# A change to a kernel

A Trainium2 kernel in raw Bass. Each change is traced through the code before it is run; then its result is given, and at the end why.

## The inputs

From the reference program:

~~~python
D_MODEL = 1024
BATCH = 1
SEQ = 1024
DEPTH = 1
SB_HEADS = 8
SB_HEAD_DIM = 64
SB_WIDTH = SB_HEADS * SB_HEAD_DIM
MLA_HEADS = 4
MLA_NOPE_DIM = 128
MLA_ROPE_DIM = 64
MLA_QK_DIM = MLA_NOPE_DIM + MLA_ROPE_DIM
MLA_V_DIM = 128
MLA_Q_RANK = 384
MLA_KV_RANK = 256
MLA_WIDTH = MLA_HEADS * MLA_V_DIM
MIX_WIDTH = SB_WIDTH + MLA_WIDTH
IN_PROJ_WIDTH = 3 * SB_WIDTH + MLA_Q_RANK + MLA_KV_RANK + MLA_ROPE_DIM
D_FF = -(-8 * D_MODEL // (3 * 256)) * 256
N_MOD = 6
BLOCK_Q = 128
ROPE_THETA = 10000.0
EPS = 1e-6
kernel_name = "hymba_sb_mla_adaln_layer"
_drawn_inputs = setup_inputs
def setup_inputs(seed: int = 0) -> dict:
    key = jax.random.key(seed)
    ks = jax.random.split(key, 24)
    f32 = jnp.float32
    def w(k, shape, fan_in):
        return jax.random.normal(k, shape, f32) * (fan_in ** -0.5)
    def gain(k, n):
        return 1.0 + 0.01 * jax.random.normal(k, (DEPTH, n), f32)
    x = jax.random.normal(ks[0], (BATCH, SEQ, D_MODEL), f32)
    c = jax.random.normal(ks[1], (BATCH, D_MODEL), f32)
    offsets = jax.random.randint(ks[2], (BATCH, 1), 0, 512, dtype=jnp.int32)
    positions = offsets + jnp.arange(SEQ, dtype=jnp.int32)[None, :]
    return {
        "x": x,
        "c": c,
        "positions": positions,
        "w_ada": w(ks[3], (DEPTH, D_MODEL, N_MOD * D_MODEL), D_MODEL) * 0.5,
        "b_ada": 0.01 * jax.random.normal(ks[4], (DEPTH, N_MOD * D_MODEL), f32),
        "norm_attn": gain(ks[5], D_MODEL),
        "norm_ffn": gain(ks[6], D_MODEL),
        "w_in": w(ks[7], (DEPTH, D_MODEL, IN_PROJ_WIDTH), D_MODEL),
        "q_a_norm": gain(ks[8], MLA_Q_RANK),
        "w_q_up": w(ks[9], (DEPTH, MLA_Q_RANK, MLA_HEADS * MLA_QK_DIM), MLA_Q_RANK),
        "kv_a_norm": gain(ks[10], MLA_KV_RANK),
        "w_kv_up": w(ks[11], (DEPTH, MLA_KV_RANK, MLA_HEADS * (MLA_NOPE_DIM + MLA_V_DIM)), MLA_KV_RANK),
        "q_norm": gain(ks[12], MLA_QK_DIM),
        "k_nope_norm": gain(ks[13], MLA_NOPE_DIM),
        "k_rope_norm": gain(ks[14], MLA_ROPE_DIM),
        "out_norm_sb": gain(ks[15], SB_WIDTH),
        "out_norm_mla": gain(ks[16], MLA_WIDTH),
        "w_out": w(ks[17], (DEPTH, MIX_WIDTH, D_MODEL), MIX_WIDTH),
        "w_gate": w(ks[18], (DEPTH, D_MODEL, D_FF), D_MODEL),
        "w_up": w(ks[19], (DEPTH, D_MODEL, D_FF), D_MODEL),
        "w_down": w(ks[20], (DEPTH, D_FF, D_MODEL), D_FF),
    }
def setup_inputs(seed=0):
    import zlib
    import numpy as np
    out = dict(_drawn_inputs(seed))
    spreads = {}
    factors = {'b_ada': 3.931,
     'norm_attn': 8.0,
     'norm_ffn': 8.0,
     'q_a_norm': 8.0,
     'kv_a_norm': 8.0,
     'q_norm': 8.0,
     'k_nope_norm': 8.0,
     'k_rope_norm': 8.0,
     'out_norm_sb': 8.0,
     'out_norm_mla': 8.0}
    for name, (base, spread) in spreads.items():
        noise = np.random.default_rng([zlib.crc32(name.encode()), seed]).standard_normal(out[name].shape)
        drawn = base * np.exp(spread * noise) if base else spread * noise
        out[name] = __import__('jax').numpy.asarray(drawn.astype(out[name].dtype))
    for name, factor in factors.items():
        out[name] = (out[name] * factor).astype(out[name].dtype)
    return out
~~~

## The kernel

This version passes the check below. Parts that the changes do not touch are left out, as marked.

~~~python
import numpy as np
from contextlib import ExitStack
import concourse.bass as bass
from concourse import mybir
F32 = mybir.dt.float32
F32R = mybir.dt.float32r
BF16 = mybir.dt.bfloat16
I32 = mybir.dt.int32
ALU = mybir.AluOpType
ACT = mybir.ActivationFunctionType
AX = mybir.AxisListType
P = 128
S = 1024
# ... lines 14 to 17 left out
MH, NOPE, ROPE, VD = 4, 128, 64, 128
# ... lines 19 to 47 left out
        self.eng, self.sem, self.base, self.n, self.at = eng, sem, 0, 0, 0
# ... lines 49 to 56 left out
        self.at = self.base + i * per
# ... lines 58 to 60 left out
        self.at = self.base
ORDER0 = [7, 1, 5, 3, 2, 4, 0, 6]
UNITS = [(e, i) for e in range(2) for i in ORDER0]
NU = len(UNITS)
LAG = 3
NM, NS = MH // 2 * NU, SBH // 2 * NU
# ... lines 67 to 75 left out
def build(nc, xT, cols_d, rows_d, grow_d, pos_d, ada1_d, ada2_d, win_d, qup_d, kvup_d, wout_d, gu_d, down_d, x2_d, t_d, out_d):
    ctx = ExitStack()
    base = 16512
    def at(name, shape, dt, kb):
        return nc.alloc_sbuf_tensor_at(name, shape, dt, offset=base + int(kb * 1024))
# ... lines 81 to 127 left out
    ada2 = at("ada2", [P, 4 * D], F32, 106)
    acc2 = at("acc2", [P, 4 * D], F32, 122)
    sql = [at(f"sql{s}", [P, S], F32, 66 + 4 * s) for s in range(3)]
    diagl = [at("diagl0", [P, NT, P], F32, 138), at("diagl1", [P, NT, P], F32, 78)]
    UQH = at("UQH", [P, 3, MH * QK], F32R, 106)
    UQL = at("UQL", [P, 3, MH * QK], F32R, 115)
    UKH = at("UKH", [P, 2, D], F32R, 124)
    UKL = at("UKL", [P, 2, D], F32R, 132)
    LH = [at(f"LH{s}", [P, 5, P], F32R, 10 + 2.5 * s) for s in range(2)]
    LL = [at(f"LL{s}", [P, 5, P], F32R, 15 + 2.5 * s) for s in range(2)]
    work = [at(f"work{s}", [P, 1408], F32, 20 + 5.5 * s) for s in range(2)]
    ksq = at("ksq", [P, 9 * ROPE], F32, 202)
    rot = [at("rot0", [P, 6, ROPE], F32, 140), at("rot1", [P, 6, ROPE], F32, 206)]
    rope_c = at("rope_c", [P, 5, 2, HALF], F32, 31)
    rope_s = at("rope_s", [P, 5, 2, HALF], F32, 32.25)
    QN = at("QN", [P, MH, S], F32, 142)
    KN = at("KN", [P, MH, S], F32, 158)
    VM = at("VM", [P, NT, MH * VD], F32, 174)
    QRK = at("QRK", [P, 3, S], F32, 190)
# ... lines 147 to 159 stand in the diff
    pairQL = at("pairQL", [P, S], F32R, 110)
    pairKH = at("pairKH", [P, S], F32R, 114)
    pairKL = at("pairKL", [P, S], F32R, 118)
    headQ = [at("headQ0", [P, S], F32R, 26), at("headQ1", [P, S], F32R, 122)]
    headKH = [at("headKH0", [P, S], F32R, 30), at("headKH1", [P, S], F32R, 126)]
    headKL = [at("headKL0", [P, S], F32R, 138), at("headKL1", [P, S], F32R, 130)]
    beta = [at(f"beta{s}", [P, S], F32, 142 + 4 * s) for s in range(2)]
    omb = [at(f"omb{s}", [P, S], F32, 150 + 4 * s) for s in range(2)]
    left = [at(f"left{s}", [P, S + 8], F32, 158 + 4.5 * s) for s in range(2)]
    wT = [at(f"wT{s}", [P, S], F32, 167 + 4 * s) for s in range(2)]
    grow = at("grow", [P, 2, 512], F32, 176)
    o_sb = at("o_sb", [P, SBH * NT, SBD], F32, 190)
    mixH = at("mixH", [P, KD, S], F32R, 82)
    mixL = at("mixL", [P, KD, S], F32R, 114)
    junk = at("junk", [P, 512], F32, 98)
    ostage = [at(f"ostage{s}", [P, 2, 512], F32, 148 + 4 * s) for s in range(2)]
    x2 = at("x2", [P, KD, S], F32, 34)
    sq2 = [at(f"sq2{s}", [P, S], F32, 66 + 4 * s) for s in range(2)]
    sqa = at("sqa", [P, S], F32, 74)
# ... lines 179 to 207 left out
    xres = at("xres", [P, KD, 512], F32, 90)
    yst = at("yst", [P, KD, 512], F32, 106)
    ps = ctx.enter_context(nc.psum_tensor("ps", [P, 8, 512], F32))
    def pair(b, n=S):
        return ps[:, b:b + 2, :].rearrange("p b n -> p (b n)")[:, 0:n]
    names = """small_in pool_const trig_args trig_done silu_c_done x_sq x_add x_turned stat_ms stat_r stat_diag stat_bc silu_zero ada_part acc1_done mod1_mm a1_done
        xr_done h_done hH_done hL_done split_h split_l pe_tile in_evac ada2_in ada_acc mod2_mm mod2_sum low_sq low_add low_mm low_done
        dve lh_done ll_done q_mm kv_mm q_sq k_sq q_ms q_r k_ms q_free kr_free rk_done kv_free k_scaled work_done tr_done
        t_act t_dve vt_mm vt_even vt_odd low_over kr_zero left_one kr_h kr_l
        m_h m_l m_qk m_max m_nm m_exp m_tr m_ta m_tv m_av m_o
        sk_zero s_h s_l s_qk s_nb s_b s_scan s_wd s_tr s_ta s_av s_o
        grow_in o_sq o_ms o_r o_scaled o_mm mix_h mix_l x2_in sqa_zero sqa_done x2_done x2_half half_mm x2_sq x2_spill r2_mm xn2_done h2H_done
        h2L_done h2f_done silu_done t_done x_s x_h x_l g_s g_h g_l g_mm g_s1 g_c g_silu g_t
        d_h d_l th_done tl_done d_tile d_mm xres_in y_done y_out""".split()
    sem = {n: ctx.enter_context(nc.semaphore(n)) for n in names}
    ada1_in = [ctx.enter_context(nc.semaphore(f"ada1_in{k}")) for k in range(KD // 2)]
    xin_in = [ctx.enter_context(nc.semaphore(f"xin_in{k}")) for k in range(4)]
    sraw_in = [ctx.enter_context(nc.semaphore(f"sraw_in{k}")) for k in range(2)]
# ... lines 226 to 231 stand in the diff
    def after(n):
        return n + 1 + PRIME
    def one(ap):
        return ap.rearrange("p o n -> p (o n)")
    def stick_heads(tt):
        return o_sb[:].rearrange("p (h v) n -> p h v n", v=NT)[:, :, ORDER0.index(tt), :]
    def by_heads(ap):
        return ap.rearrange("p (h n) -> p h n", n=SBD)
    def stick_out(i, v):
        if i == SBH // 2 - 1 and v >= NU - OUT_GROUP:
            return 6 + (v + 1) % 2, 0
        return 6 + v // OUT_GROUP % 2, v % OUT_GROUP * SBD
    def stick_copies(tt):
        v = NT + ORDER0.index(tt)
        whole = (SBH // 2 - 1) * NU // OUT_GROUP
        if v < NU - OUT_GROUP:
            return whole + v // OUT_GROUP + 1
        return whole + (NU - OUT_GROUP) // OUT_GROUP + v - (NU - OUT_GROUP) + 1
# ... lines 250 to 264 left out
    def _(sp):
# ... lines 266 to 277 left out
        for g in range(KD // 2):
            sp.dma_start(ada1[:, g], ada1_d[g]).then_inc(ada1_in[g], 16)
        step = 0
        for t0, n in SEGMENTS[:-1]:
            def body(i, t0=t0, step=step):
                for u in range(2):
                    load_raw(t0 + 2 + 2 * i + u, t0 + u, i, one(win_d[bass.ds(t0 + 2 + 2 * i + u, 1)].rearrange("o p n -> p o n")))
                sp.wait_ge(sem["ada_acc"], step + i + 1)
                sp.dma_start(ada2[:], one(ada2_d[bass.ds(step + i, 1)].rearrange("o p n -> p o n"))).then_inc(sem["ada2_in"], 16)
            repeat(sp, n, body)
            step += n
        for k in range(3):
            load_raw(N_IN + k, N_IN + k, 0, qup_d[k])
        for k in range(2):
            load_raw(N_IN + 3 + k, N_IN + 3 + k, 0, kvup_d[k])
        def stack_head(p, e):
            own, other = slice(64 * e, 64 * e + 64), slice(64 - 64 * e, 128 - 64 * e)
            sp.wait_ge(sem["s_h"], 2 * p + 2)
            sp.wait_ge(sem["s_l"], 2 * p + 2)
# ... lines 297 to 302 stand in the diff
        sp.wait_ge(sem["m_av"], after(2 * NU - 1))
        sp.dma_start(grow[:], grow_d).then_inc(sem["grow_in"], 16)
        for p in range(1, SBH // 2):
            for e in range(2):
                sp.wait_ge(sem["s_qk"], after((p - 1) * NU + 8 * e + 7))
                stack_head(p, e)
        sp.dma_start(x2[:], xT.rearrange("j p n -> p j n")).then_inc(sem["x2_in"], 16)
        sp.wait_ge(sem["s_qk"], after((SBH // 2 - 1) * NU + 7))
        for u in range(2):
            load_raw(raw_index(H_OUT) + u, raw_index(H_OUT) + u, 0, wout_d[u])
        with sp.Fori(0, N_OUT // 2 - 1) as i:
            for u in range(2):
                r = raw_index(H_OUT) + 2 + u
                load_raw(r + 2 * i, r, i, one(wout_d[bass.ds(2 + u + 2 * i, 1)].rearrange("o p n -> p o n")))
        for u in range(2):
            r = raw_index(H_GU) + u
            load_raw(r, r, 0, gu_d[u])
        sp.wait_ge(sem["x2_half"], 4)
        sp.dma_start(x2_d.rearrange("j p n -> p j n"), x2[:]).then_inc(sem["x2_spill"], 16)
# ... lines 322 to 369 left out
    def _(pool):
# ... lines 371 to 393 left out
        rsqrt(0, 0)
        pool.wait_ge(sem["hL_done"], KD)
        pool.memset(acc2[:], 0.0).then_inc(sem["ada_acc"], 1)
        for k, (a, b) in enumerate(((0, 1), (0, 2), (1, 2))):
            pool.wait_ge(sem["low_sq"], (2, 3, 5)[k])
            if k:
                pool.wait_ge(sem["low_add"], k)
            nc.gpsimd.tensor_tensor(sql[a][:], sql[a][:], sql[b][:], ALU.add).then_inc(sem["low_add"], 1)
        rsqrt(1, 1)
        rsqrt(2, 2)
        def head_rsqrt(i):
            for u in range(2):
                tt = 2 * i + u
                pool.wait_ge(sem["q_ms"], tt + 1)
                nc.gpsimd.tensor_tensor(rstd[:, u, 0:4], qms[:, u, 0:4], nhalf[:, 0:4], ALU.pow).then_inc(sem["q_r"], 1)
                pool.wait_ge(sem["k_ms"], tt + 1)
                nc.gpsimd.tensor_tensor(rstd[:, u, 4:9], qms[:, u, 4:9], nhalf[:, 0:5], ALU.pow).then_inc(sem["rk_done"], 1)
        repeat(pool, NT // 2, head_rsqrt)
# ... lines 412 to 418 stand in the diff
            o = 64 * (1 - e)
            pool.memset(headKL[e][o:o + 64, :].bitcast(F32), 0.0).then_inc(sem["sk_zero"], 1)
            pool.wait_ge(sem["sk_zero"], e + 1)
        for s in range(2):
            pool.memset(left[s][:, 0:1], 1.0).then_inc(sem["left_one"], 1)
        pool.wait_ge(sem["left_one"], 2)
        for tt in range(NT):
            pool.wait_ge(sem["o_ms"], tt + 1)
            nc.gpsimd.tensor_tensor(ors[:, ORDER0[tt], :], oms[:, ORDER0[tt], :], nhalf[:, 0:2], ALU.pow).then_inc(sem["o_r"], 1)
        pool.wait_ge(sem["mix_l"], NT)
        pool.memset(sqa[:], 0.0).then_inc(sem["sqa_zero"], 1)
        for hf in range(2):
            rsqrt(3 + hf, 3, 4 * hf, 4 * hf + 4)
        for hf in range(2):
            if hf == 0:
                pool.wait_ge(sem["g_mm"], NQ * NSU)
                pool.wait_ge(sem["x2_spill"], 16)
            else:
# ... lines 437 to 443 left out
    def _(act):
        for n in ("in_evac", "lh_done", "q_sq", "k_sq", "kv_free", "k_scaled", "t_act", "m_exp", "m_ta", "s_nb", "s_b", "s_ta", "silu_done"):
            act.sem_inc(sem[n], PRIME)
        A = nc.scalar.activation
        def split(h, par, i):
# ... lines 449 to 451 left out
            A(WH[par % 2][:], raw[r % 2][:], ACT.Copy).then_inc(sem["split_h"], 1)
# ... lines 453 to 470 left out
        def in_tile(t, par, i, dst, last=False):
# ... lines 472 to 474 left out
            A(dst, pair(2 * (par % 2)), ACT.Copy).then_inc(sem["in_evac"], 1)
# ... lines 476 to 502 left out
        def up_split(k):
            r = N_IN + k
            act.wait_ge(raw_in[r % 2], 16 * (r // 2 + 1))
            dst, src = (UQH[:, k, :], raw[r % 2][:, 0:MH * QK]) if k < 3 else (UKH[:, k - 3, :], raw[r % 2][:])
            A(dst, src, ACT.Copy).then_inc(sem["split_h"], 1)
# ... lines 508 to 516 left out
        def low_split(tt, s):
            act.wait_ge(sem["kv_mm"], after(tt - 2))
            A(LH[s][:], lowT[:, 0:5, bass.ds(tt * P, P)], ACT.Copy).then_inc(sem["lh_done"], 1)
        def turn_out(tt):
            act.wait_ge(sem["tr_done"], after(tt))
            A(QN[:, :, bass.ds(tt * P, P)], ps[:, 4, :].rearrange("p (h n) -> p h n", h=MH), ACT.Copy).then_inc(sem["t_act"], 1)
            A(QRK[:, :, bass.ds(tt * P, P)], ps[:, 6, 0:3 * P].rearrange("p (h n) -> p h n", h=3), ACT.Copy).then_inc(sem["t_act"], 1)
        def up_tile(tt, s, first=False, last=False):
            act.wait_ge(sem["q_mm"], after(tt))
            act.wait_ge(sem["tr_done"], after(tt - 2))
            A(work[s][:, 0:MH * QK].rearrange("p (b n) -> p b n", b=2), ps[:, 0:2, 0:384], ACT.Square).then_inc(sem["q_sq"], 1)
# ... lines 528 to 532 left out
            A(ksq[:, 0:512].rearrange("p (h n) -> p h n", h=MH), kv[:, :, 0, :], ACT.Square).then_inc(sem["k_sq"], 1)
            A(ksq[:, 512:576], ps[:, 7, 64:128], ACT.Square).then_inc(sem["k_sq"], 1)
            A(work[s][:, 768:896], kv[:, 0, 0, :], ACT.Copy).then_inc(sem["kv_free"], 1)
            A(work[s][:, 1024:1408].rearrange("p (h n) -> p h n", h=3), kv[:, 1:MH, 0, :], ACT.Copy).then_inc(sem["kv_free"], 1)
            A(one3(VM[:, bass.ds(tt, 1), :]), kv[:, :, 1, :], ACT.Copy).then_inc(sem["kv_free"], 1)
            if not first:
                turn_out(tt - 1)
            act.wait_ge(sem["rk_done"], after(tt))
            act.wait_ge(sem["kv_free"], 3 * tt + 3 + PRIME)
            for h in range(MH):
                o = 768 if h == 0 else 896 + 128 * h
                A(work[s][:, o:o + P], work[s][:, o:o + P], ACT.Copy, scale=rstd[:, s, 4 + h:5 + h]).then_inc(sem["k_scaled"], 1)
        def one3(ap):
            return ap.rearrange("p o (h n) -> p (o h) n", h=MH)
        act.wait_ge(sem["pe_tile"], after(N_IN - 1))
        act.wait_ge(sem["split_l"], N_IN + N_UP)
        low_split(0, 0)
        up_tile(0, 0, first=True)
        def up_pair(i):
            for u in range(2):
                up_tile(1 + 2 * i + u, (1 + u) % 2)
        repeat(act, 3, up_pair)
        up_tile(NT - 1, 1, last=True)
        def values_out(tt):
            act.wait_ge(sem["vt_mm"], tt + 1)
            A(VS[:, tt, :], ps[:, tt, :], ACT.Copy).then_inc(sem["vt_even"], 1)
        def mla_split(p, e, t=slice(0, S)):
# ... lines 560 to 566 stand in the diff
        values_out(0)
        values_out(2)
        act.wait_ge(sem["t_act"], 2 * (NT - 1) + PRIME)
        act.wait_ge(sem["t_dve"], after(NT - 2))
        mla_split(0, 0, slice(0, S - P))
        turn_out(NT - 1)
        act.wait_ge(sem["t_act"], 2 * NT + PRIME)
# ... lines 574 to 583 stand in the diff
            n = G0[v] * P
            A(pmT[v % 2][:, 0:n], ps[:, 4, 0:n], ACT.Copy).then_inc(sem["m_ta"], 1)
        def stick_copy(u, v):
            act.wait_ge(sem["s_tr"], after(u))
            act.wait_ge(sem["s_av"], after(u - 2))
            n = BLOCKS[v] * P
            A(wT[v % 2][:, 0:n], pair(4, n), ACT.Copy).then_inc(sem["s_ta"], 1)
        def stick_q(p):
            if p == 0:
                act.wait_ge(sem["m_qk"], after(NU + 7))
            for e in range(2):
                act.wait_ge(head_in[e], 16 * HEAD_DMAS * p)
            A(pairQH[:], qkT[:, p, :], ACT.Copy).then_inc(sem["s_h"], 1)
        def stick_k(p):
            A(pairKH[:], qkT[:, 4 + p, :], ACT.Copy).then_inc(sem["s_h"], 1)
        def mla_squares(tt):
            A(junk[:], o_mla[:, tt, :], ACT.Square, accum_out=oss[:, tt, 1:2]).then_inc(sem["o_sq"], 1)
        def stick_squares(tt):
            A(by_heads(junk[:]), stick_heads(tt), ACT.Square, accum_out=oss[:, tt, 0:1]).then_inc(sem["o_sq"], 1)
        def mla_step(u):
# ... lines 604 to 611 left out
            if v == SPLIT1:
                mla_split(p, 1)
            if v == SPLIT0:
                if p == 0:
                    mla_split(1, 0)
# ... lines 617 to 650 left out
        for tt in range(3):
            act.wait_ge(sem["s_o"], stick_copies(ORDER0[tt]) + PRIME)
            act.wait_ge(sem["o_sq"], NT + tt)
            stick_squares(ORDER0[tt])
            if tt < 2:
                stick_copy(NS - 2 + tt, NU - 2 + tt)
        for tt in range(3, NT):
            act.wait_ge(sem["s_o"], stick_copies(ORDER0[tt]) + PRIME)
            act.wait_ge(sem["o_sq"], NT + tt)
            stick_squares(ORDER0[tt])
        for tt in range(NT):
# ... lines 662 to 664 left out
            A(mixH[:, :, tt * P:(tt + 1) * P], mix_banks(tt), ACT.Copy).then_inc(sem["mix_h"], 1)
# ... lines 666 to 702 left out
        def sum_high(k, dst, src):
            act.wait_ge(sem["x_s"], k + 1)
            A(dst, src[:], ACT.Copy).then_inc(sem["x_h"], 1)
# ... lines 706 to 712 left out
        def slot_high(u, q):
# ... lines 714 to 717 left out
            A(slH[q][:], operand(u, q), ACT.Copy).then_inc(sem["g_h"], 1)
# ... lines 719 to 725 left out
        A(h2H[:, 0:4, 512:S], tB[:], ACT.Copy).then_inc(sem["x_h"], 1)
        for u in range(NSU):
            for q in range(NQ):
                act.wait_ge(sem["g_mm"], NQ * u + q + 1)
                if q == Q_G1:
                    if u:
                        act.wait_ge(sem["g_c"], 5 * (u - 1) + 1)
                    A(s1[:], ps[:, B_A, :], ACT.Copy).then_inc(sem["g_s1"], 1)
# ... lines 734 to 745 left out
        def down_split(d):
# ... lines 747 to 751 left out
            A(TH[d % 2][:], traw[d % 2][:], ACT.Copy).then_inc(sem["th_done"], 1)
            act.wait_ge(d_in[d % 2], 16 * (d // 2 + 1))
            A(dWH[d % 2][:], draw[d % 2][:], ACT.Copy).then_inc(sem["d_h"], 1)
# ... lines 755 to 757 left out
    def _(dve):
        for n in ("q_free", "kr_free", "work_done", "t_dve", "m_max", "m_nm", "m_tv", "m_o", "s_scan", "s_wd", "s_o", "t_done", "ll_done", "x2_done", "sqa_done"):
            dve.sem_inc(sem[n], PRIME)
        V = nc.vector
# ... lines 762 to 775 left out
        ch(V.tensor_scalar(turns[:], turns[:], magic, None, ALU.subtract))
# ... lines 777 to 791 left out
        def wsplit(h, par):
            r = raw_index(par)
            dve.wait_ge(sem["split_h"], h + (r - par) + 1)
            V.tensor_tensor(WL[par % 2][:], raw[r % 2][:], WH[par % 2][:], ALU.subtract).then_inc(sem["split_l"], 1)
# ... lines 796 to 811 left out
        for hf in range(2):
            t = slice(4 * hf, 4 * hf + 4)
            V.tensor_tensor(diag1[:, t, :], ident[:].unsqueeze(1).broadcast_to([P, 4, P]), rms[:, 0, t].unsqueeze(2).broadcast_to([P, 4, P]), ALU.mult).then_inc(sem["stat_diag"], 1)
        wsplit(1, 1)
        def scale_shift(g):
            dve.wait_ge(sem["mod1_mm"], g + 1)
            j = slice(2 * g, 2 * g + 2)
# ... lines 819 to 824 left out
        def h_low(j):
            dve.wait_ge(sem["hH_done"], j + 1)
            dve.wait_ge(sem["h_done"], j + 1)
            V.tensor_tensor(hL[:, j, :], x_in[:, j, :], hH[:, j, :], ALU.subtract).then_inc(sem["hL_done"], 1)
# ... lines 829 to 858 left out
        for k, (b, n) in enumerate(((6, QR), (4, KVR))):
# ... lines 860 to 874 left out
        def up_split(k):
            r = N_IN + k
            dve.wait_ge(sem["split_h"], r + 1)
            if k < 3:
                V.tensor_tensor(UQL[:, k, :], raw[r % 2][:, 0:MH * QK], UQH[:, k, :], ALU.subtract).then_inc(sem["split_l"], 1)
            else:
                V.tensor_tensor(UKL[:, k - 3, :], raw[r % 2][:], UKH[:, k - 3, :], ALU.subtract).then_inc(sem["split_l"], 1)
# ... lines 882 to 894 left out
        def low_split(tt, s):
            dve.wait_ge(sem["lh_done"], after(tt))
            V.tensor_tensor(LL[s][:], lowT[:, 0:5, bass.ds(tt * P, P)], LH[s][:], ALU.subtract).then_inc(sem["ll_done"], 1)
        def turn_out(tt):
            dve.wait_ge(sem["tr_done"], after(tt))
            V.tensor_scalar(KN[:, :, bass.ds(tt * P, P)], ps[:, 5, :].rearrange("p (h n) -> p h n", h=MH), cols[:, C_KN:C_KN + 1], None, ALU.mult).then_inc(sem["t_dve"], 1)
        def up_tile(tt, s, first=False, last=False):
            w = work[s]
            dve.wait_ge(sem["q_sq"], after(tt))
            ch(V.reduce_sum(ssq[:, s, 0:4], w[:, 0:MH * QK].rearrange("p (h n) -> p h n", h=MH), axis=AX.X))
# ... lines 905 to 909 left out
            for h in range(MH):
# ... lines 911 to 914 left out
            ch(V.reduce_sum(ssq[:, s, 4:8], ksq[:, 0:512].rearrange("p (h n) -> p h n", h=MH), axis=AX.X))
# ... lines 916 to 930 left out
            ch.sync()
            ch(V.tensor_tensor(rot[s][:, 0:5, 0:HALF], rope_c[:, :, 0, :], rope_s[:, :, 1, :], ALU.subtract))
            ch(V.tensor_tensor(rot[s][:, 0:5, HALF:ROPE], rope_c[:, :, 1, :], rope_s[:, :, 0, :], ALU.add))
            ch.sync()
            V.tensor_copy(rot[s][:, 5, :], rot[s][:, 4, :]).then_inc(sem["work_done"], 1)
        dve.wait_ge(sem["trig_done"], 1)
        dve.wait_ge(sem["pe_tile"], after(N_IN - 1))
        low_split(0, 0)
        up_tile(0, 0, first=True)
        def up_pair(i):
            for u in range(2):
                up_tile(1 + 2 * i + u, (1 + u) % 2)
        UPC = 9
        with dve.Fori(0, 3) as i:
            ch.begin(i, 2 * UPC)
            up_pair(i)
        ch.end(3, 2 * UPC)
        up_tile(NT - 1, 1, last=True)
# ... lines 949 to 961 stand in the diff
        turn_out(NT - 1)
        mla_split(0, 0, slice(S - P, S))
# ... lines 964 to 971 stand in the diff
                dve.wait_ge(sem["m_tr"], after(i * NU + v))
                dve.wait_ge(sem["m_av"], after(i * NU + v - 2))
                n0, n = G0[v] * P, BLOCKS[v] * P
                V.tensor_copy(pmT[v % 2][:, n0:n], ps[:, 5, 0:n - n0]).then_inc(sem["m_tv"], 1)
        def stick_q(p):
            dve.wait_ge(sem["s_h"], 2 * p + 1)
            V.tensor_tensor(pairQL[:], qkT[:, p, :], pairQH[:], ALU.subtract).then_inc(sem["s_l"], 1)
        def stick_k(p):
            dve.wait_ge(sem["s_h"], 2 * p + 2)
            V.tensor_tensor(pairKL[:], qkT[:, 4 + p, :], pairKH[:], ALU.subtract).then_inc(sem["s_l"], 1)
        def maxima(done, recips):
            return min(done, NM) + recips + PRIME
        def mla_finish(u):
            p, k = divmod(u, NU)
            e, qt = UNITS[k]
            dve.wait_ge(sem["m_av"], after(u))
            V.reciprocal(rden[:, k:k + 1], den[:, k:k + 1]).then_inc(sem["m_max"], 1)
            dve.wait_ge(sem["m_max"], maxima(u + 4, u + 1))
            V.tensor_scalar(o_mla[:, qt, (2 * p + e) * VD:(2 * p + e + 1) * VD], ps[:, 6 + k % 2, 0:VD], rden[:, k:k + 1], None, ALU.mult).then_inc(sem["m_o"], 1)
        def mla_step(u):
            p, v = divmod(u, NU)
            n = BLOCKS[v] * P
            dve.wait_ge(sem["m_qk"], after(u))
            V.reduce_max(mx[:, v:v + 1], pair(2 * (v % 2), n), axis=AX.X).then_inc(sem["m_max"], 1)
            dve.wait_ge(sem["m_max"], maxima(u + 1, max(0, u - 3)))
            V.tensor_scalar(nmx[:, v:v + 1], mx[:, v:v + 1], -(QK ** -0.5), None, ALU.mult).then_inc(sem["m_nm"], 1)
            if u >= 2:
                mla_copy((u - 2) // NU, (u - 2) % NU)
            if u >= 3:
                mla_finish(u - 3)
            if v == SPLIT1:
                mla_split(p, 1)
            if v == SPLIT0:
                if p == 0:
                    mla_split(1, 0)
                else:
                    stick_q(0)
                    stick_k(0)
        def stick_output(u):
            i, k = divmod(u, NU)
            single = u >= NS - OUT_GROUP
            if single or k % OUT_GROUP == OUT_GROUP - 1:
                w = 1 if single else OUT_GROUP
                bank, c = stick_out(i, k)
                dve.wait_ge(sem["s_av"], after(u))
                V.tensor_copy(o_sb[:, u + 1 - w:u + 1, :], by_heads(ps[:, bank, c + SBD - w * SBD:c + SBD])).then_inc(sem["s_o"], 1)
        def stick_step(u):
            i, v = divmod(u, NU)
            last = i == SBH // 2 - 1
            n = BLOCKS[v] * P
            dve.wait_ge(sem["s_nb"], after(u))
            dve.wait_ge(sem["s_wd"], after(u - 2))
            V.tensor_tensor_scan(left[v % 2][:, 1:n], omb[v % 2][:, 0:n - 1], omb[v % 2][:, 0:n - 1], 1.0, ALU.mult, ALU.bypass).then_inc(sem["s_scan"], 1)
            if u < 2:
                mla_copy(MH // 2 - 1, NU - 2 + u)
            dve.wait_ge(sem["s_b"], after(u))
# ... lines 1028 to 1039 left out
        def head_mean_squares(tt):
            dve.wait_ge(sem["o_sq"], NT + tt + 1)
            V.tensor_scalar(oms[:, ORDER0[tt], :], oss[:, ORDER0[tt], :], 1.0 / 512, EPS, ALU.mult, ALU.add).then_inc(sem["o_ms"], 1)
# ... lines 1043 to 1053 left out
        for tt in range(NT + 1):
            if tt < NT:
                dve.wait_ge(sem["o_r"], ORDER0.index(tt) + 1)
# ... lines 1057 to 1060 left out
            if tt >= 1:
                k = tt - 1
                dve.wait_ge(sem["mix_h"], k + 1)
                V.tensor_tensor(mixL[:, :, k * P:(k + 1) * P], mix_banks(k), mixH[:, :, k * P:(k + 1) * P], ALU.subtract).then_inc(sem["mix_l"], 1)
# ... lines 1065 to 1082 left out
        def half_residual(k):
# ... lines 1084 to 1088 left out
            t = slice(512 * hf, 512 * hf + 512)
            xt = x2[:, KD - 2 + u, t]
            V.scalar_tensor_tensor(xt, ps[:, 2 * u + hf, :], mod2[:, KD - 2 + u:KD - 1 + u], xt, ALU.mult, ALU.add).then_inc(sem["x2_half"], 1)
        def half_add(k):
            t = slice(512 * (k // 2), 512 * (k // 2) + 512)
# ... lines 1094 to 1096 left out
        def modulate_half(n):
# ... lines 1098 to 1102 left out
            if n >= 1:
                hf, j = (n - 1) // KD, (n - 1) % KD
                t = slice(512 * hf, 512 * hf + 512)
                dve.wait_ge(sem["h2H_done"], n)
                V.scalar_tensor_tensor(h2L[:, j, t], h2f[:, j, t], mod2[:, 8 + j:9 + j], h2H[:, j, t], ALU.add, ALU.subtract).then_inc(sem["h2L_done"], 1)
        def half_means(hf):
            dve.wait_ge(sem["r2_mm"], hf + 1)
            t = slice(4 * hf, 4 * hf + 4)
# ... lines 1111 to 1142 left out
        V.tensor_tensor(tA[:], block_of(0, 1), block_of(0, 0), ALU.subtract).then_inc(sem["x_s"], 1)
        dve.wait_ge(sem["x_s"], 1)
        V.tensor_tensor(tB[:], block_of(1, 1), tA[:], ALU.subtract).then_inc(sem["x_s"], 1)
        dve.wait_ge(sem["x_h"], 1)
        V.tensor_tensor(t1L[:], tA[:], t1H[:], ALU.subtract).then_inc(sem["x_l"], 1)
# ... lines 1148 to 1150 left out
        V.tensor_tensor(tA[:], block_of(1, 0), tB[:], ALU.subtract).then_inc(sem["x_s"], 1)
        wsplit(H_GU + 3, H_GU + 3)
        dve.wait_ge(sem["x_h"], 2)
        V.tensor_tensor(t2L[:], tB[:], t2H[:], ALU.subtract).then_inc(sem["x_l"], 1)
        dve.wait_ge(sem["x_l"], 2)
        V.tensor_tensor(tB[:], block_of(1, 1), block_of(0, 1), ALU.subtract).then_inc(sem["x_s"], 1)
        dve.wait_ge(sem["x_h"], 3)
        dve.wait_ge(t_out[0], 16)
        V.tensor_tensor(t4L[:], tA[:], t4H[:], ALU.subtract).then_inc(sem["x_l"], 1)
        def weight_sums(u):
# ... lines 1161 to 1163 left out
            V.tensor_tensor(ssum[:, 2, :], w[:, 0, 0, :], w[:, 1, 0, :], ALU.subtract).then_inc(sem["g_s"], 1)
            dve.wait_ge(sem["g_s"], 4 * u + 1)
            V.tensor_tensor(ssum[:, 1, :], ssum[:, 0, :], w[:, 0, 0, :], ALU.subtract).then_inc(sem["g_s"], 1)
            dve.wait_ge(sem["g_s"], 4 * u + 3)
            V.tensor_tensor(ssum[:, 3, :], w[:, 0, 1, :], ssum[:, 1, :], ALU.subtract).then_inc(sem["g_s"], 1)
        def slot_low(u, q):
            if u < NSU:
                dve.wait_ge(sem["g_h"], NQ * u + q + 1)
                V.tensor_tensor(slL[q][:], operand(u, q), slH[q][:], ALU.subtract).then_inc(sem["g_l"], 1)
# ... lines 1173 to 1180 left out
        V.tensor_tensor(h2L[:, 0:4, 512:S], tB[:], h2H[:, 0:4, 512:S], ALU.subtract).then_inc(sem["x_l"], 1)
# ... lines 1182 to 1213 left out
        def down_split(d):
            dve.wait_ge(sem["th_done"], d + 1)
            V.tensor_tensor(TL[d % 2][:], traw[d % 2][:], TH[d % 2][:], ALU.subtract).then_inc(sem["tl_done"], 1)
            dve.wait_ge(sem["d_h"], d + 1)
            V.tensor_tensor(dWL[d % 2][:], draw[d % 2][:], dWH[d % 2][:], ALU.subtract).then_inc(sem["d_l"], 1)
# ... lines 1219 to 1238 left out
    def _(pe):
        for n in ("pe_tile", "q_mm", "kv_mm", "tr_done", "m_qk", "m_tr", "m_av", "s_qk", "s_tr", "s_av"):
            pe.sem_inc(sem[n], PRIME)
        mm = nc.tensor.matmul
        def three(out, lh, ll, rh, rl, first, last):
            mm(out, lh, rh, start=first, stop=False)
            mm(out, lh, rl, start=False, stop=False)
            return mm(out, ll, rh, start=False, stop=last)
        def proj_tile(h, par, b, XH, XL):
            pe.wait_ge(sem["split_l"], h + (raw_index(par) - par) + 1)
            s = par % 2
            for j in range(KD):
                for k, (l, r) in enumerate(((WH, XH), (WH, XL), (WL, XH))):
                    for hf in range(2):
                        last = mm(ps[:, b + hf, :], l[s][:, j * P:(j + 1) * P], r[:, j, 512 * hf:512 * hf + 512],
                                  start=(j == 0 and k == 0), stop=(j == KD - 1 and k == 2))
            last.then_inc(sem["pe_tile"], 1)
        def half_chunk(s, b, hf, j, XH, XL):
            w, t = slice(j * P, (j + 1) * P), slice(512 * hf, 512 * hf + 512)
            return three(ps[:, b + hf, :], WH[s][:, w], WL[s][:, w], XH[:, j, t], XL[:, j, t], j == 0, j == KD - 1)
        def broadcast(k, diag, b, halves=(0, 1)):
            pe.wait_ge(sem["stat_diag"], k + 2)
            for hf in halves:
                ins = mm(ps[:, b + hf, :], ones[:], diag[:, 4 * hf:4 * hf + 4, :].rearrange("p t n -> p (t n)"), start=True, stop=True)
# ... lines 1263 to 1268 left out
        def mod1_rows(g):
# ... lines 1270 to 1275 left out
            for k in range(KD):
                c = k % 4
                last = mm(ps[32 * c:32 * c + 32, 4 + g % 2, :], silu_w[:, k, :], ada1[:, g, k, :], start=(k < 4), stop=(k >= 4))
            last.then_inc(sem["ada_part"], 1)
        def mod1_columns(g):
            pe.wait_ge(sem["acc1_done"], g + 1)
            for m in range(4):
                last = mm(ps[:, 4 + g % 2, m:m + 1], acc1[g % 2][:, m * P:(m + 1) * P], ones[:, 0:1], start=True, stop=True)
            last.then_inc(sem["mod1_mm"], 1)
        for _ in range(WARM):
            mm(ps[:, 0, 0:P], identb[:], identb[:], start=True, stop=True)
        mod1_rows(0)
        for hf in range(2):
            pe.wait_ge(sem["stat_diag"], hf + 1)
            mm(ps[:, 6 + hf, :], ones[:], diag1[:, 4 * hf:4 * hf + 4, :].rearrange("p t n -> p (t n)"), start=True, stop=True).then_inc(sem["stat_bc"], 1)
# ... lines 1291 to 1297 left out
        for n in range(KD + LAG):
            if n < KD:
                w = slice(n * P, (n + 1) * P)
                pe.wait_ge(sem["hH_done"], n + 1)
                for k, l in enumerate((WH, WL)):
                    for hf in range(2):
                        mm(ps[:, hf, :], l[0][:, w], hH[:, n, 512 * hf:512 * hf + 512], start=(n == 0 and k == 0), stop=False)
# ... lines 1305 to 1311 left out
            if n < KD:
                pe.wait_ge(sem["hL_done"], n + 1)
                for hf in range(2):
                    last = mm(ps[:, hf, :], WH[0][:, w], hL[:, n, 512 * hf:512 * hf + 512], start=False, stop=(n == KD - 1))
# ... lines 1316 to 1346 left out
        def turn(tt, s):
# ... lines 1348 to 1352 left out
            for h in range(MH):
# ... lines 1354 to 1359 left out
        def up_tile(tt, s, first=False):
            pe.wait_ge(sem["ll_done"], after(tt))
            pe.wait_ge(sem["q_free"], 4 * tt + PRIME)
            for k in range(3):
                for c in range(2):
                    last = three(ps[:, c, 0:384], LH[s][:, k, :], LL[s][:, k, :], UQH[:, k, 384 * c:384 * (c + 1)], UQL[:, k, 384 * c:384 * (c + 1)], k == 0, k == 2)
            last.then_inc(sem["q_mm"], 1)
            pe.wait_ge(sem["kv_free"], 3 * tt + PRIME)
            for k in range(2):
                for c in range(2):
                    last = three(ps[:, 2 + c, :], LH[s][:, 3 + k, :], LL[s][:, 3 + k, :], UKH[:, k, 512 * c:512 * (c + 1)], UKL[:, k, 512 * c:512 * (c + 1)], k == 0, k == 1)
# ... lines 1371 to 1374 left out
        def krT(tt):
            return lowT[:, 5, bass.ds(tt * P, P)]
        for tt in range(NT):
            up_tile(tt, tt % 2, first=(tt == 0))
        def values_turn(tt):
            for c in range(4):
                last = nc.tensor.transpose(ps[:, tt, c * P:(c + 1) * P], vT[:, c, tt * P:(tt + 1) * P], ident[:])
            last.then_inc(sem["vt_mm"], 1)
        pe.wait_ge(sem["q_free"], 4 * NT + PRIME)
        values_turn(0)
        values_turn(1)
        pe.wait_ge(sem["kv_free"], 3 * NT + PRIME)
        values_turn(2)
        values_turn(3)
        turn(NT - 1, 1)
        pe.wait_ge(sem["t_act"], 2 * NT + PRIME)
        pe.wait_ge(sem["t_dve"], after(NT - 1))
        for tt in range(4, NT):
            values_turn(tt)
# ... lines 1394 to 1400 stand in the diff
        def stick_scores(p, e, q0, out, k0, w, diagonal):
            q, k = slice(q0, q0 + P), slice(k0, k0 + w)
            mm(out, headQ[e][:, q], headKH[e][:, k], start=True, stop=False)
            last = mm(out, headQ[e][:, q], headKL[e][:, k], start=False, stop=not diagonal)
            if diagonal:
                last = mm(out[:, 0:P], identb[:], mask_sb[:], start=False, stop=True)
            return last
        def qk(pre, i, v, scores):
            (e, qt), n = UNITS[v], BLOCKS[v] * P
            for c0 in range(0, n, 512):
                w = min(512, n - c0)
                last = scores(i, e, qt * P, ps[:, 2 * (v % 2) + c0 // 512, 0:w], qt * P + c0, w, c0 == 0)
            last.then_inc(sem[pre + "_qk"], 1)
        def mla_turn(i, v):
            u, b = i * NU + v, BLOCKS[v]
            pe.wait_ge(sem["m_exp"], after(u))
            pe.wait_ge(sem["m_ta"], after(u - 1))
            pe.wait_ge(sem["m_tv"], i * NG1 + G1_BEFORE[v] + PRIME)
            for k in range(b):
# ... lines 1420 to 1422 left out
        def mla_values(i, v):
# ... lines 1424 to 1429 left out
            for k in range(b):
                last = mm(ps[:, 6 + v % 2, 0:VD], pmT[v % 2][:, k * P:(k + 1) * P],
# ... lines 1432 to 1435 left out
            pe.wait_ge(sem["s_wd"], after(u))
            pe.wait_ge(sem["s_ta"], after(u - 1))
            for k in range(b):
                last = nc.tensor.transpose(ps[:, 4 + k // 4, k % 4 * P:(k % 4 + 1) * P], beta[v % 2][:, k * P:(k + 1) * P], ident[:])
            last.then_inc(sem["s_tr"], 1)
        def stick_values(i, v):
            u, b = i * NU + v, BLOCKS[v]
            e, qt = UNITS[v]
            bank, c = stick_out(i, v)
            if v % OUT_GROUP == 0:
                pe.wait_ge(sem["s_o"], after(u // OUT_GROUP - 2))
            elif c == 0:
                pe.wait_ge(sem["s_o"], after(u // OUT_GROUP - 2 + v % OUT_GROUP))
            pe.wait_ge(sem["s_ta"], after(u))
            for k in range(b):
                last = mm(ps[:, bank, c:c + SBD], wT[v % 2][:, k * P:(k + 1) * P],
                          VS[:, qt + k, (2 * i + e) * SBD:(2 * i + e + 1) * SBD], start=(k == 0), stop=(k == b - 1))
            last.then_inc(sem["s_av"], 1)
# ... lines 1454 to 1464 stand in the diff
            if v == 0:
                pe.wait_ge(*(head_in[0], 16 * HEAD_DMAS * (i + 1)))
            elif v == NU // 2:
                pe.wait_ge(*(head_in[1], 16 * HEAD_DMAS * (i + 1)))
            if u == 0:
                pe.wait_ge(sem["sk_zero"], 1)
            elif u == NU // 2:
                pe.wait_ge(sem["sk_zero"], 2)
        def scores(n):
            if n < NM:
                if n >= 2:
                    pe.wait_ge(sem["m_exp"], after(n - 2))
                mla_ready(n)
                qk("m", n // NU, n % NU, mla_scores)
            elif n < NM + NS:
                u = n - NM
                if u < 2:
                    pe.wait_ge(sem["m_exp"], after(n - 2))
# ... lines 1483 to 1486 left out
        def turned(n):
            if n < NM:
                mla_turn(n // NU, n % NU)
            else:
                u = n - NM
                if u == 0:
                    pe.wait_ge(sem["m_ta"], after(NM - 1))
                    pe.wait_ge(sem["m_tv"], 2 * NG1 + PRIME)
                stick_turn(u // NU, u % NU)
        def values(n):
            if n < NM:
                mla_values(n // NU, n % NU)
            else:
                u = n - NM
                if u == 0:
                    pe.wait_ge(sem["m_o"], after(NM - 2))
                elif u == OUT_GROUP:
                    pe.wait_ge(sem["m_o"], after(NM - 1))
# ... lines 1505 to 1511 stand in the diff
        pe.wait_ge(sem["vt_even"], NT // 2)
        pe.wait_ge(sem["vt_odd"], NT // 2)
        for n in range(NM + NS):
            scores(n + 2)
            turned(n)
            if n:
                values(n - 1)
        values(NM + NS - 1)
        def mix(tt):
            pe.wait_ge(sem["o_scaled"], 2 * tt + 2)
            if tt >= 2:
                pe.wait_ge(sem["mix_l"], tt - 1)
            for c in range(8):
                last = nc.tensor.transpose(ps[:, 2 * (tt % 2) + c // 4, c % 4 * P:(c % 4 + 1) * P], ostage[tt % 2][:, c // 4, c % 4 * P:(c % 4 + 1) * P], ident[:])
            last.then_inc(sem["o_mm"], 1)
        for tt in range(NT // 2 + 1):
            mix(tt)
        mix_at = {(0, 4): 5, (1, 0): 6, (1, 4): 7}
# ... lines 1530 to 1587 left out
        def product(u, q):
            xh, xl = x_block[q]
            for c in range(4):
                w = slice(c * P, (c + 1) * P)
                for k, (l, r) in enumerate(((slH, xh), (slH, xl), (slL, xh))):
                    last = mm(ps[:, Q_BANK[q], :], l[q][:, w], r[:, c, :], start=(c == 0 and k == 0 and q not in (Q_G2, Q_S4)),
# ... lines 1594 to 1629 left out
        def down_tile(d):
# ... lines 1631 to 1633 left out
            for o in range(KD):
# ... lines 1635 to 1642 left out
                w = slice(o * P, (o + 1) * P)
                last = three(ps[:, O_BANK[o], :], dWH[d % 2][:, w], dWL[d % 2][:, w], TH[d % 2][:], TL[d % 2][:], f == 0, f == NF - 1)
# ... lines 1645 to 1649 left out
    ctx.close()
def kernel(**inputs):
# ... lines 1652 to 1658 left out
    arrays = {
# ... lines 1660 to 1669 left out
        "qup": c(g["w_q_up"][0].reshape(3, P, MH * QK)),
# ... lines 1671 to 1684 left out
~~~

## The check

Each version is built for the chip and then run in the instruction-level simulator with its race detector on. The run must end, and the outputs must be finite and agree with the reference within bounds. A version can fail by a data race, a semaphore race, a deadlock, NaN or inf, wrong values, a read of memory that it has not written, or a refusal by the build. The simulator fills memory that was never written with NaN and refuses most reads of bytes that still belong to an earlier tile.

## Change 1, to the kernel above

~~~diff
--- before.py
+++ after.py
@@ -147,13 +147,13 @@
     VS = at("VS", [P, NT, SBH * SBD], F32, 82)
     pm = [at(f"pm{s}", [P, S], F32, 10 + 4 * s) for s in range(2)]
     pmT = [at(f"pmT{s}", [P, S], F32, 18 + 4 * s) for s in range(2)]
-    KRH = [at("KRH0", [P, S], F32R, 26), at("KRH1", [P, S], F32R, 98)]
+    KRH = at("KRH", [P, S], F32R, 98)
     KRL = [at("KRL0", [P, S], F32R, 30), at("KRL1", [P, S], F32R, 102)]
     mqH = [at(f"mqH{e}", [P, S], F32R, 106 + 16 * e) for e in range(2)]
     mqL = [at(f"mqL{e}", [P, S], F32R, 110 + 16 * e) for e in range(2)]
     mkH = [at(f"mkH{e}", [P, S], F32R, 114 + 16 * e) for e in range(2)]
     mkL = [at(f"mkL{e}", [P, S], F32R, 118 + 16 * e) for e in range(2)]
-    mrH = [at("mrH0", [P, S], F32R, 138), at("mrH1", [P, S], F32R, 142)]
+    headR = [[at("headR00", [P, S], F32R, 138), at("headR01", [P, S], F32R, 26)], [at("headR10", [P, S], F32R, 142), at("headR11", [P, S], F32R, 146)]]
     mrL = [at("mrL0", [P, S], F32R, 202), at("mrL1", [P, S], F32R, 158)]
     o_mla = at("o_mla", [P, NT, MH * VD], F32, 66)
     pairQH = at("pairQH", [P, S], F32R, 106)
@@ -226,6 +226,7 @@
     d_in = [ctx.enter_context(nc.semaphore(f"d_in{k}")) for k in range(2)]
     t_out = [ctx.enter_context(nc.semaphore(f"t_out{k}")) for k in range(2)]
     traw_in = [ctx.enter_context(nc.semaphore(f"traw_in{k}")) for k in range(2)]
+    rope_in = [ctx.enter_context(nc.semaphore(f"rope_in{e}")) for e in range(2)]
     head_in = [ctx.enter_context(nc.semaphore(f"head_in{e}")) for e in range(2)]
     raw_in = [ctx.enter_context(nc.semaphore(f"raw_in{k}")) for k in range(2)]
     block = ctx.enter_context(nc.Block())
@@ -297,6 +298,11 @@
             for dst, src in ((headQ[e][own, :], pairQH[own, :]), (headQ[e][other, :], pairQL[own, :]), (headKH[e][own, :], pairKH[own, :]),
                              (headKH[e][other, :], pairKH[own, :]), (headKL[e][own, :], pairKL[own, :])):
                 sp.dma_start(dst.bitcast(F32), src.bitcast(F32)).then_inc(head_in[e], 16)
+        for p in range(MH // 2):
+            sp.wait_ge(sem["m_l"], 6 + 6 * p)
+            for e in range(2):
+                own, other = slice(64 * e, 64 * e + 64), slice(64 - 64 * e, 128 - 64 * e)
+                sp.dma_start(headR[p][e][other, :].bitcast(F32), mrL[p][own, :].bitcast(F32)).then_inc(rope_in[p], 16)
         stack_head(0, 0)
         sp.wait_ge(sem["m_qk"], after(2 * NU - 1))
         stack_head(0, 1)
@@ -412,7 +418,6 @@
         pool.wait_ge(sem["low_over"], 1)
         for e in range(2):
             o = 64 * (1 - e)
-            pool.memset(KRH[e][o:o + 64, :].bitcast(F32), 0.0).then_inc(sem["kr_zero"], 1)
             pool.memset(KRL[e][o:o + 64, :].bitcast(F32), 0.0).then_inc(sem["kr_zero"], 1)
         for e, u in ((0, NU + 7), (1, 2 * NU - 1)):
             pool.wait_ge(sem["m_qk"], after(u))
@@ -560,7 +565,9 @@
             if p or e:
                 act.wait_ge(sem["m_qk"], PRIME if p == 0 else after(NU * (p - 1) + (7 if e == 0 else NU - 1)))
             if e == 0:
-                A(mrH[p][:, t], QRK[:, p, t], ACT.Copy).then_inc(sem["m_h"], 1)
+                for f in range(2):
+                    own = slice(64 * f, 64 * f + 64)
+                    A(headR[p][f][own, t], QRK[own, p, t], ACT.Copy).then_inc(sem["m_h"], 1)
             A(mqH[e][:, t], QN[:, 2 * p + e, t], ACT.Copy).then_inc(sem["m_h"], 1)
             A(mkH[e][:, t], KN[:, 2 * p + e, t], ACT.Copy).then_inc(sem["m_h"], 1)
         act.wait_ge(sem["ll_done"], after(NT - 1))
@@ -574,10 +581,9 @@
         act.wait_ge(sem["t_dve"], after(NT - 1))
         act.sem_inc(sem["low_over"], 1)
         mla_split(0, 0, slice(S - P, S))
-        for e in range(2):
-            o = 64 * e
-            A(KRH[e][o:o + 64, :], QRK[o:o + 64, 2, :], ACT.Copy).then_inc(sem["kr_h"], 1)
-            values_out(4 + 2 * e)
+        A(KRH[:], QRK[:, 2, :], ACT.Copy).then_inc(sem["kr_h"], 1)
+        values_out(4)
+        values_out(6)
         def mla_copy(u, v):
             act.wait_ge(sem["m_tr"], after(u))
             act.wait_ge(sem["m_av"], after(u - 2))
@@ -949,13 +955,14 @@
         def values_out(tt):
             dve.wait_ge(sem["vt_mm"], tt + 1)
             V.tensor_copy(VS[:, tt, :], ps[:, tt, :]).then_inc(sem["vt_odd"], 1)
-        def mla_split(p, e, t=slice(0, S), done=3):
-            ops = [(mqL[e], QN[:, 2 * p + e, t], mqH[e]), (mkL[e], KN[:, 2 * p + e, t], mkH[e])]
+        def mla_split(p, e, t=slice(0, S), done=4):
+            ops = [(mqL[e][:, t], QN[:, 2 * p + e, t], mqH[e][:, t]), (mkL[e][:, t], KN[:, 2 * p + e, t], mkH[e][:, t])]
             if e == 0:
-                ops = [(mrL[p], QRK[:, p, t], mrH[p])] + ops
+                halves = [slice(64 * f, 64 * f + 64) for f in range(2)]
+                ops = [(mrL[p][own, t], QRK[own, p, t], headR[p][f][own, t]) for f, own in enumerate(halves)] + ops
             for k, (lo, x, hi) in enumerate(ops):
-                dve.wait_ge(sem["m_h"], done + 5 * p + 3 * e + k + 1)
-                V.tensor_tensor(lo[:, t], x, hi[:, t], ALU.subtract).then_inc(sem["m_l"], 1)
+                dve.wait_ge(sem["m_h"], done + 6 * p + 4 * e + k + 1)
+                V.tensor_tensor(lo, x, hi, ALU.subtract).then_inc(sem["m_l"], 1)
         values_out(1)
         values_out(3)
         mla_split(0, 0, slice(0, S - P), 0)
@@ -964,8 +971,8 @@
         dve.wait_ge(sem["low_over"], 1)
         for e in range(2):
             o = 64 * e
-            dve.wait_ge(sem["kr_h"], e + 1)
-            V.tensor_tensor(KRL[e][o:o + 64, :], QRK[o:o + 64, 2, :], KRH[e][o:o + 64, :], ALU.subtract).then_inc(sem["kr_l"], 1)
+            dve.wait_ge(sem["kr_h"], 1)
+            V.tensor_tensor(KRL[e][o:o + 64, :], QRK[o:o + 64, 2, :], KRH[o:o + 64, :], ALU.subtract).then_inc(sem["kr_l"], 1)
             values_out(5 + 2 * e)
         def mla_copy(i, v):
             if BLOCKS[v] > 1:
@@ -1394,7 +1401,11 @@
         def mla_scores(p, e, q0, out, k0, w, diagonal):
             q, k = slice(q0, q0 + P), slice(k0, k0 + w)
             three(out, mqH[e][:, q], mqL[e][:, q], mkH[e][:, k], mkL[e][:, k], True, False)
-            last = three(out, mrH[p][:, q], mrL[p][:, q], KRH[e][:, k], KRL[e][:, k], False, not diagonal)
+            if (p, e) == (0, 0) and q0 // P in ORDER0[:2]:
+                last = three(out, headR[0][0][0:64, q], mrL[0][0:64, q], KRH[0:64, k], KRL[0][0:64, k], False, not diagonal)
+            else:
+                mm(out, headR[p][e][:, q], KRH[:, k], start=False, stop=False)
+                last = mm(out, headR[p][e][:, q], KRL[e][:, k], start=False, stop=not diagonal)
             if diagonal:
                 last = mm(out[:, 0:P], identb[:], mask_mla[:], start=False, stop=True)
             return last
@@ -1454,11 +1465,16 @@
         def mla_ready(u):
             p, v = divmod(u, NU)
             if v == 0:
-                pe.wait_ge(sem["m_l"], 6 + 5 * p)
+                pe.wait_ge(sem["m_l"], 8 + 6 * p)
+                if p:
+                    pe.wait_ge(rope_in[1], 32)
             elif v == NU // 2:
-                pe.wait_ge(sem["m_l"], 8 + 5 * p)
+                pe.wait_ge(sem["m_l"], 10 + 6 * p)
+            if u == 2:
+                pe.wait_ge(rope_in[0], 32)
+                pe.wait_ge(sem["kr_zero"], 1)
             if u == NU // 2:
-                pe.wait_ge(sem["kr_zero"], 4)
+                pe.wait_ge(sem["kr_zero"], 2)
                 pe.wait_ge(sem["kr_l"], 2)
         def stick_ready(u):
             i, v = divmod(u, NU)
@@ -1505,7 +1521,6 @@
                 stick_values(u // NU, u % NU)
         pe.wait_ge(sem["vt_even"], 2)
         pe.wait_ge(sem["vt_odd"], 2)
-        pe.wait_ge(sem["kr_zero"], 2)
         pe.wait_ge(sem["kr_l"], 1)
         scores(0)
         scores(1)
~~~

### Trace

1. The hunks, in order.
   - Buffers: `KRH` becomes one tile at 98. `mrH` becomes `headR`, with tiles at 138 and 26 (pass 0) and at 142 and 146 (pass 1).
   - Semaphores: `rope_in[0..1]` are new.
   - SP: for each p, two 64-partition DMAs copy from `mrL[p]` into the other half of `headR[p][e]`, behind `m_l >= 6 + 6*p`.
   - Pool: the `KRH` memsets go, so `kr_zero` totals 2.
   - ACT `mla_split`: two half-partition copies replace the `mrH` copy. `KRH` is written by one copy, so `kr_h` totals 1.
   - DVE `mla_split`: two half subtractions, with `done=4` and factors 6 and 4. `KRL` waits for `kr_h >= 1`.
   - PE `mla_scores`: three 64-row matmuls for the first two units, otherwise two stacked matmuls.
   - PE `mla_ready`: counts 8, 10, 14 and 16, plus waits on `rope_in` and `kr_zero`. The early `kr_zero` wait goes.

2. Counts of `m_h` and `m_l`. The partial `mla_split(0, 0, slice(0, S - P), 0)` gives 4 and the tail gives 4 more, 8 in all. `(0,1)` adds 2 (10), `(1,0)` adds 4 (14), `(1,1)` adds 2 (16).
   - DVE waits: the tail starts at 4+0+0+1 = 5, `(0,1)` at 4+4+1 = 9, `(1,0)` at 4+6+1 = 11, `(1,1)` at 4+6+4+1 = 15. Each matches the ACT increment it needs.
   - PE waits 8 and 10 for pass 0, 14 and 16 for pass 1, which is the same series.

3. SP. `m_l >= 6` is 4 plus the two tail `mrL` halves, so all of `mrL[0]` is written. `m_l >= 12` is 10 plus the two `mrL[1]` halves. PE requires `rope_in[0] >= 32` at u = 2 and `rope_in[1] >= 32` at u = 16, both being two DMAs of 16. No mixed-count trouble arises, since each wait is for the full total. SP reaches `m_l >= 12` before `stack_head(0, 0)`. That increment depends on PE reaching the pass 0 unit of SPLIT0, which of the two `rope_in` semaphores needs only `rope_in[0]`, issued earlier. No cycle is visible.

4. The stacked product. For e = 0, rows 0..63 hold the high rope part of q and rows 64..127 its low part, copied from `mrL[p][0:64]`. Which k rows do they meet? `KRH` takes all 128 rows of `QRK[:, 2, :]`. The old kernel used rows 64..127 of the same slice for e = 1, and `stack_head` uses the same trick, so the natural reading is that both halves hold the shared rope key; the transposes of `turn` that feed them are left out. `KRL[0]` is zero in rows 64..127, leaving high times low. That gives hh + lh + hl, as before. Units 0 and 1 (q tiles 7 and 1, e = 0) use rows 0..63 of each operand, four F32R tiles starting at partition 0. The untouched DMA half is not read there, and `ORDER0[:2]` is [7, 1], exactly those units.

5. `kr_zero`. Units 0 and 1 read no zero half. u = 2 waits for 1, which covers `KRL[0]`; u = 8 waits for 2. The removed early wait has no other reader behind it.

6. `headR11` at 146..150 covers `QN` head 1 (142 + 4). Does DVE still read it in `mla_split(0, 1)` when ACT writes in `mla_split(1, 0)`? ACT's wait is `m_qk >= after(7)`, and PE takes `m_l >= 10` only at unit 8, so the `m_l` count does not show that this wait covers it. The ACT wait for `m_nm` in `mla_step` and the values of SPLIT0 and SPLIT1 are not printed. With SPLIT1 earlier, a later `m_nm` on the strict-FIFO DVE queue would cover it. This stays open. Later users of 146 (`beta[1]`, `ostage`) come after PE has finished pass 1's scores.

7. `headR01` at 26..30 covers what? `KRH0` stood there, but ACT wrote it after `low_over`. `work1` starts at 20 + 5.5 = 25.5 and is 1408 * 4 = 5632 bytes, so it runs 25.5..31. Byte 26 KiB is column 128 of `work[1]`. The first split, t = 0..895, writes `headR[0][1][64:128, 0:896]`, KiB 26 to 29.5, which is columns 128..1023 of `work[1]` on partitions 64..127.

8. Who uses `work[1]` last? Tile 7 runs with s = 1: `up_tile(NT - 1, 1, last=True)`. It holds the q heads in 0..767 and the first k head in 768..895, which ACT scales in place. PE transposes them in `turn(NT - 1, 1)`. The body of `turn` is partly left out, but its outputs in banks 4, 5 and 6 become `QN`, `KN` and `QRK`, and `work` is the only printed holder of the scaled q and k heads. `up_tile` also waits for `tr_done` at `after(tt - 2)` before refilling `work[s]`, which marks the transposes as its readers.

9. Does anything order ACT's early write behind `turn(7)`? ACT's order is: `ll_done >= after(7)`, `values_out(0)`, `values_out(2)` with `vt_mm >= 3`, `t_act >= 2 * (NT - 1) + PRIME`, `t_dve >= after(NT - 2)`, `mla_split(0, 0, slice(0, S - P))`, and only then `turn_out(NT - 1)`, which waits for `tr_done >= after(7)`.
   - PE's order is `values_turn(0)`, `(1)`, `(2)`, `(3)`, then `turn(NT - 1, 1)`. `vt_mm >= 3` is met by `values_turn(2)`, before the turn.
   - `ll_done` is a DVE split made before tile 7's matmuls. `t_act` and `t_dve` concern tile 6. In `mla_split`, `if p or e` is false, so there is no `m_qk` wait.
   - Nothing here reaches the tile 7 turn.

10. Could the split be harmless because `work[1]` was copied elsewhere? `rot1` (206) holds only rope rows. The nope heads sit in `work`, and head 0 of k is at 768..895, inside the overwritten columns. ACT's copy may land before or while the transposes of tile 7 read. `low_over`, incremented after `turn_out(NT - 1)` and `t_dve >= after(NT - 1)`, is the fence that guarded 26 before. The new early write stands in front of it, while `headR00` at 138 is clear of `work`.

11. Weighing. The counts and the stacked algebra hold. The certain fault is the unordered ACT write to `headR[0][1]` against PE's read of `work[1]` for tile 7, and it comes before any score. If the copy wins the race, values are also damaged, but the detector should report the overlap first. The forecast is a data race.

Verdict before the run: it fails with a data race (chance of passing: 5 in 100).

### Result

The version failed with a data race.

~~~text
RaceCondition: Single-core race (core 0)
WRITE(headR01_144) without proper synchronization with prior op READ(work1_117) which is DVE instruction #272, but this WRITE is only synchronized with DVE instructions through #268.
Prior Instruction I-3484 : DVE TensorTensor out=[dt.float32@rope_s_122_set:[[320, 128], [64, 5], [1, 32]]] in=[dt.float32@work1_117_set+128:[[1408, 128], [192, 5], [1, 32]], dt.float32@trig_58_set+480:[[512, 128], [0, 5], [1, 32]]] op=AluOpType.mult  update:S[dve]++1
Current Instruction I-1245 : ACT Activation out=[dt.float32r@headR01_144_set+65536:[[1024, 64], [1, 896]]] in=[dt.float32@QRK_126_set+196608:[[3072, 64], [1, 896]], 0, 1, 0] func=ActivationFunctionType.Copy  update:S[m_h]++1
~~~

## Trying a fix

Steps 7 to 9 already found it: `headR01` at 26 KiB lies inside `work1`. ACT's first copy, 64 partitions by 896 columns, waits only for DVE #268, while #272 still reads `work1` from column 128. It must follow tile 7's last readers.

~~~diff
--- before.py
+++ after.py
@@ -233,4 +233,6 @@
     def after(n):
         return n + 1 + PRIME
+    def rope_halves(t):
+        return [(slice(0, 64), t)] + ([(slice(64, 128), slice(0, S))] if t.stop == S else [])
     def one(ap):
         return ap.rearrange("p o n -> p (o n)")
@@ -300,5 +302,5 @@
                 sp.dma_start(dst.bitcast(F32), src.bitcast(F32)).then_inc(head_in[e], 16)
         for p in range(MH // 2):
-            sp.wait_ge(sem["m_l"], 6 + 6 * p)
+            sp.wait_ge(sem["m_l"], 5 + 6 * p)
             for e in range(2):
                 own, other = slice(64 * e, 64 * e + 64), slice(64 - 64 * e, 128 - 64 * e)
@@ -566,7 +568,6 @@
                 act.wait_ge(sem["m_qk"], PRIME if p == 0 else after(NU * (p - 1) + (7 if e == 0 else NU - 1)))
             if e == 0:
-                for f in range(2):
-                    own = slice(64 * f, 64 * f + 64)
-                    A(headR[p][f][own, t], QRK[own, p, t], ACT.Copy).then_inc(sem["m_h"], 1)
+                for f, (own, c) in enumerate(rope_halves(t)):
+                    A(headR[p][f][own, c], QRK[own, p, c], ACT.Copy).then_inc(sem["m_h"], 1)
             A(mqH[e][:, t], QN[:, 2 * p + e, t], ACT.Copy).then_inc(sem["m_h"], 1)
             A(mkH[e][:, t], KN[:, 2 * p + e, t], ACT.Copy).then_inc(sem["m_h"], 1)
@@ -956,9 +957,8 @@
             dve.wait_ge(sem["vt_mm"], tt + 1)
             V.tensor_copy(VS[:, tt, :], ps[:, tt, :]).then_inc(sem["vt_odd"], 1)
-        def mla_split(p, e, t=slice(0, S), done=4):
+        def mla_split(p, e, t=slice(0, S), done=3):
             ops = [(mqL[e][:, t], QN[:, 2 * p + e, t], mqH[e][:, t]), (mkL[e][:, t], KN[:, 2 * p + e, t], mkH[e][:, t])]
             if e == 0:
-                halves = [slice(64 * f, 64 * f + 64) for f in range(2)]
-                ops = [(mrL[p][own, t], QRK[own, p, t], headR[p][f][own, t]) for f, own in enumerate(halves)] + ops
+                ops = [(mrL[p][own, c], QRK[own, p, c], headR[p][f][own, c]) for f, (own, c) in enumerate(rope_halves(t))] + ops
             for k, (lo, x, hi) in enumerate(ops):
                 dve.wait_ge(sem["m_h"], done + 6 * p + 4 * e + k + 1)
@@ -1466,9 +1466,9 @@
             p, v = divmod(u, NU)
             if v == 0:
-                pe.wait_ge(sem["m_l"], 8 + 6 * p)
+                pe.wait_ge(sem["m_l"], 7 + 6 * p)
                 if p:
                     pe.wait_ge(rope_in[1], 32)
             elif v == NU // 2:
-                pe.wait_ge(sem["m_l"], 10 + 6 * p)
+                pe.wait_ge(sem["m_l"], 9 + 6 * p)
             if u == 2:
                 pe.wait_ge(rope_in[0], 32)
~~~

The whole of `headR[0][1]` is now split in the tail call, after ACT has waited for `tr_done` and `t_dve` of tile 7, so every reader of `work1` is finished. The partial call gives 3 counts and the tail 4; the totals become 7, 9, 13 and 15, and SP waits for 5 and 11. The main risk is a second race at `headR11` over `QN`, whose cover rests on left-out waits. A pass is likely. Chance of passing: 80 in 100.

The patched version passed the check.

The run bears out that partitions 64 to 127 of `headR[0][1]`, the half that ACT copies, may be split over all columns in the tail call, behind tile 7's waits, and that the counts 7, 9, 13 and 15 with SP's 5 and 11 agree; the other half is filled by DMA. That ACT's wait for `tr_done` covers PE's last read of `work1` rests on the left-out body of `turn`; the wait for `t_dve` covers the DVE read in the message. The patched version was not run on a chip. It cures the fault and keeps the stacked product. It gives up the early split of 896 columns for that half. The cover for `headR11` still rests on left-out waits; no failure showed there.

## Why change 1 failed

Bytes of a scratch tile may be overwritten by a compute engine other than TensorE through another tile only behind waits or explicit drains that cover every engine's last access to those bytes. That rule comes from the code and the message. Before the change, `KRH[0]` at 26 was written behind `low_over`, which follows ACT's waits for `tr_done` and `t_dve` of tile 7. The Trainium skill ("The Big Picture") says engines run independently and synchronize only through semaphores, so a chip can feed overwritten rope inputs to DVE; not run.

The trace in hindsight. The forecast of a data race was right. Steps 7 and 9 decided it, and both recount correctly. Step 8, "which marks the transposes as its readers", leaves out the other reader: DVE reads `work1` for the rope step, on all partitions. Step 11, "against PE's read of `work[1]`", names another partner than the message, which gives a DVE TensorTensor. An overlap with PE is likely too, but it is unreported, and it rests on the left-out body of `turn`. The counts in steps 2, 3 and 5 stand for change 1. Step 6 left `headR11` at 146 open on unprinted SPLIT values; the patched version does not move that address, and it passed.

To carry over. When a split's destination moves onto bytes held by a scratch tile, convert both to columns, then list every engine that reads or writes those columns and partitions in the scratch's last trip, the Vector step as well as the transposes, and find a wait ahead of the earliest partial write that covers each.
